# A change to a kernel

A Trainium2 kernel in Tile for eight cores. Each change is traced through the code before it is run; then its result is given, and at the end why.

## The inputs

From the reference program:

~~~python
D_MODEL = 2048
BATCH = 1
SEQ = 256
DEPTH = 1
HEAD_DIM = 128
MOBA_HEADS = 8
MOBA_BLOCK = 256
MOBA_TOPK = 3
MOBA_Q_CHUNK = 32
SB_HEADS = 8
SB_Q_BLOCK = 128
POOL_WINDOWS = (2, 4, 8, 16)
POOL_GROUPS = len(POOL_WINDOWS)
POOL_GROUP = 256
POOL_WIDTH = POOL_GROUP * POOL_GROUPS
MOBA_WIDTH = MOBA_HEADS * HEAD_DIM
SB_WIDTH = SB_HEADS * HEAD_DIM
N_BRANCH = 3
IN_WIDTH = 3 * MOBA_WIDTH + POOL_WIDTH + 3 * SB_WIDTH + N_BRANCH * D_MODEL
D_FF = -(-8 * D_MODEL // (3 * 256)) * 256
REL_BUCKETS = 32
REL_MAX_EXACT = 16
REL_MAX_DIST = 2048
EPS = 1e-6
NEG = -1e30
kernel_name = "hybrid_moba_pool_stickbreak_block"
_drawn_inputs = setup_float32
def setup_float32(seed: int = 0) -> dict:
    key = jax.random.key(0)
    ks = jax.random.split(key, 16)
    nrm = lambda k, shape, fan: jax.random.normal(k, shape, jnp.float32) * (fan ** -0.5)
    return {
        "x": jax.random.normal(ks[0], (BATCH, SEQ, D_MODEL), jnp.float32),
        "norm_mix": 1.0 + 0.02 * jax.random.normal(ks[1], (DEPTH, D_MODEL), jnp.float32),
        "norm_ffn": 1.0 + 0.02 * jax.random.normal(ks[2], (DEPTH, D_MODEL), jnp.float32),
        "w_in": nrm(ks[3], (DEPTH, D_MODEL, IN_WIDTH), D_MODEL),
        "w_pool": nrm(ks[4], (DEPTH, POOL_GROUPS, POOL_GROUP, POOL_GROUP), POOL_GROUP),
        "pool_scale": 1.0 + 0.02 * jax.random.normal(ks[5], (DEPTH, POOL_WIDTH), jnp.float32),
        "w_br_a": nrm(ks[6], (DEPTH, MOBA_WIDTH, D_MODEL), MOBA_WIDTH),
        "w_br_b": nrm(ks[7], (DEPTH, POOL_WIDTH, D_MODEL), POOL_WIDTH),
        "w_br_c": nrm(ks[8], (DEPTH, SB_WIDTH, D_MODEL), SB_WIDTH),
        "w_out": nrm(ks[9], (DEPTH, D_MODEL, D_MODEL), D_MODEL),
        "w_gate": nrm(ks[10], (DEPTH, D_MODEL, D_FF), D_MODEL),
        "w_up": nrm(ks[11], (DEPTH, D_MODEL, D_FF), D_MODEL),
        "w_down": nrm(ks[12], (DEPTH, D_FF, D_MODEL), D_FF),
        "rel_bias": 0.5 * jax.random.normal(ks[13], (MOBA_HEADS, REL_BUCKETS), jnp.float32),
        "norm_final": 1.0 + 0.02 * jax.random.normal(ks[14], (D_MODEL,), jnp.float32),
    }
def setup_float32(seed=0):
    import zlib
    import numpy as np
    out = dict(_drawn_inputs(seed))
    spreads = {}
    factors = {'norm_mix': 4.138, 'norm_ffn': 12.543, 'pool_scale': 6.064, 'norm_final': 7.749}
    for name, (base, spread) in spreads.items():
        noise = np.random.default_rng([zlib.crc32(name.encode()), seed]).standard_normal(out[name].shape)
        drawn = base * np.exp(spread * noise) if base else spread * noise
        out[name] = __import__('jax').numpy.asarray(drawn.astype(out[name].dtype))
    for name, factor in factors.items():
        out[name] = (out[name] * factor).astype(out[name].dtype)
    return out
def setup_inputs():
    return {k: jnp.asarray(v).astype(jnp.bfloat16) for k, v in setup_float32(0).items()}
~~~

## The kernel

This version passes the check below.

~~~python
import math
import ml_dtypes
import numpy as np
import concourse.bass as bass
import concourse.tile as tile
from concourse import mybir
BF = mybir.dt.bfloat16
F32 = mybir.dt.float32
AF = mybir.ActivationFunctionType
ALU = mybir.AluOpType
AX = mybir.AxisListType
ET = mybir.EngineType
A8 = ("core_a", "core_b", "hbm")
GROUPS = [list(range(8))]
D = 2048
EPS = 1e-6
NEG = -1e30
SCALE = 128 ** -0.5
RD = D ** -0.5
RSQ = "abs_reciprocal_sqrt_and_small"
def input_shard_spec():
    col = (None, None, A8)
    return {
        "w_br_a": col,
        "w_br_b": col,
        "w_br_c": col,
        "w_out": col,
        "w_gate": col,
        "w_up": col,
        "w_down": col,
        "norm_ffn": (None, A8),
        "norm_final": (A8,),
        "w_pool": (None, ("core_a", "core_b"), None, None),
        "pool_scale": (None, ("core_a", "core_b")),
        "rel_bias": (("core_b", "hbm"), None),
    }
def _bucket(d):
    n = np.maximum(d, 0)
    nf = np.maximum(n, 1).astype(np.float32)
    large = 16 + (np.log(nf / np.float32(16)) / np.float32(math.log(2048 / 16)) * 16).astype(np.int32)
    return np.where(n < 16, n, np.minimum(large, 31))
def _tables():
    dist = np.arange(384) - 127
    bias = np.zeros((34, 384), np.float32)
    ok = dist >= 0
    bias[_bucket(dist)[ok], np.arange(384)[ok]] = 1.0
    bias[32, 127] = NEG
    bias[33, ~ok] = NEG
    flags = np.zeros((8, 128, 32), np.float32)
    for c in range(8):
        fm = 1.0 if c < 4 else 0.0
        flags[c, :, 0] = fm
        flags[c, :, 1] = 1.0 - fm
        flags[c, :, 2] = -fm
        flags[c, :, 3] = fm - 1.0
        flags[c, 32, 4:6] = 1.0 - fm
        flags[c, 33, 4:6] = 1.0
        flags[c, :, 8:12] = np.arange(4) <= c // 2
        w = 2 << (c // 2)
        flags[c, :, 12] = 1.0 / w
        flags[c, :, 16:32] = w / np.minimum(np.arange(16) + (c % 2) * 128 + 1, w)
    return bias, flags
def kernel(tc, ins, outs):
    nc = tc.nc
    bf = ml_dtypes.bfloat16
    bias_np, flags_np = _tables()
    c_bias = nc.inline_tensor(bias_np.astype(bf), name="c_bias")
    c_flags = nc.inline_tensor(flags_np.reshape(1024, 32), name="c_flags")
    out = outs[0][0]
    from contextlib import ExitStack
    with ExitStack() as es:
        P = es.enter_context(tc.sbuf_pool(name="per", bufs=1))
        OV = es.enter_context(tc.sbuf_pool(name="ovl", bufs=1))
        T = es.enter_context(tc.sbuf_pool(name="tmp", bufs=2))
        ACC = es.enter_context(tc.psum_pool(name="acc", bufs=6))
        TP = es.enter_context(tc.psum_pool(name="tps", bufs=2))
        DR = es.enter_context(tc.tile_pool(name="drm", bufs=1, space=bass.MemoryType.DRAM))
        def acc(name):
            return ACC.tile([128, 512], F32, tag="acc", name=name)
        def tps(name, dt=F32):
            return TP.tile([128, 512 if dt == F32 else 1024], dt, tag="tp", name=name)
        yg = [P.tile([128, 8, 256], BF, name=f"yg{j}") for j in range(3)]
        mg = [[P.tile([128, 8, 128], BF, name=f"mg{t}{c}") for c in range(2)] for t in range(2)]
        hg = P.tile([128, 8, 2, 256], BF, name="hg")
        ssg = P.tile([128, 8, 2], F32, name="ssg")
        ag = [P.tile([128, 8, 256], BF, name=f"ag{i}") for i in range(5)]
        agh = P.tile([128, 8, 256], BF, name="agh")
        fin = P.tile([128, 8, 129], F32, name="fin")
        endc = (slice(0, 192), slice(192, 256))
        finB = [P.tile([128, 8, n], F32, name=f"finB{n}") for n in (97, 33)]
        n_sem = 3 + 4 + 4 + 1 + 6 + 3
        shared = [
            *(y[:] for y in yg), *(m[:] for mt in mg for m in mt), hg[:], ssg[:], *(a[:] for a in ag), agh[0:64], fin[:], *(f[:] for f in finB),
        ]
        g16 = P.tile([16, 128], BF, name="g16")
        idb = P.tile([128, 128], BF, name="idb")
        biasE = P.tile([34, 384], BF, name="biasE")
        relr = P.tile([32, 2], BF, name="relr")
        hold = P.tile([1, 1], BF, name="hold")
        pid = nc.sync.partition_id()
        pid_g = nc.gpsimd.partition_id()
        cc = es.enter_context(tc.collective(replica_groups=GROUPS, shared_outs=shared, sems=n_sem))
        es.enter_context(tc.manual_schedule(engines={ET.PE, ET.Activation, ET.DVE, ET.SP, ET.Pool}))
        sem_at = [0]
        def send(dst, src, pattern, acquire, behind=None):
            s = cc.sems[sem_at[0]]
            sem_at[0] += 1
            if behind is not None:
                nc.gpsimd.tensor_copy(hold[:], behind)
            inc = cc.remote_dma_broadcast_einops(dst, src, remote_sem=s, repeat=pattern)
            cc.wait_inc(s, inc, acquire=[acquire])
        AG = "R p f -> S p R f"
        stream = []
        def load(dst, src, ahead=2.6):
            i = nc.sync.dma_start(out=dst, in_=src)
            queued = 0.0
            for j in range(len(stream) - 1, -1, -1):
                if queued >= ahead or len(stream) - j > 7:
                    tc.add_manual_dep(
                        i.ins, stream[j][0].ins.name,
                        mybir.DependencyInfo(mybir.DependencyClass.Sync, mybir.DependencyReason.DATA),
                        reason="weights stream",
                    )
                    break
                queued += stream[j][1]
            stream.append((i, math.prod(dst.shape) * 2 / 330e3))
            return i
        xt = OV.tile([128, 2, D], BF, name="xt", offset=57344)
        wqkv = OV.tile([128, 16, 3, 256], BF, name="wqkv", offset=0)
        wgt = OV.tile([128, 16, 3, 256], BF, name="wgt", offset=24576)
        wu = OV.tile([128, 16, 256], BF, name="wu", offset=49152)
        wdn = OV.tile([128, 8, 5, 256], BF, name="wdn", offset=0)
        wgu2 = OV.tile([128, 16, 2, 448], BF, name="wgu2", offset=24576 + 4096)
        wbr = [OV.tile([128, 8, 256], BF, name=f"wbr{j}", offset=4096 * j) for j in range(3)]
        wout = OV.tile([128, 16, 256], BF, name="wout", offset=12288)
        wgu1 = OV.tile([128, 16, 2, 256], BF, name="wgu1", offset=74240)
        wdnh = OV.tile([128, 4, 256], BF, name="wdnh", offset=20480)
        wgh = OV.tile([128, 16, 2, 64], BF, name="wgh", offset=57344)
        xT = OV.tile([128, 16, 272], BF, name="xT", offset=65536)
        xh = OV.tile([128, 16, 144], BF, name="xh", offset=74240)
        obs = [OV.tile([128, 8, 256], BF, name=f"ob{t}", offset=65536 + 4096 * t) for t in range(2)]
        x_v = ins["x"][0].rearrange("(t p) d -> p t d", p=128)
        w_in = ins["w_in"][0]
        qkv_base = (pid // 4) * 4096 + (pid % 4) * 256
        w_qkv_v = w_in[:, bass.ds(qkv_base, 3072)].rearrange("(j p) (b c) -> p j b c", p=128, c=1024)[:, :, :, 0:256]
        w_u_v = w_in[:, bass.ds(3072 + (pid // 2) * 256, 256)].rearrange("(j p) c -> p j c", p=128)
        w_g_v = w_in[:, 7168:13312].rearrange("(j p) (b c) -> p j b c", p=128, c=2048)[:, :, :, bass.ds(pid * 256, 256)]
        for i in range(4):
            nc.scalar.dma_start(out=xt[:, :, 256 * i : 256 * i + 256], in_=x_v[:, :, 256 * i : 256 * i + 256])
            if i == 1:
                nc.scalar.dma_start(out=g16[:], in_=ins["norm_mix"][0].rearrange("(j p) -> j p", p=128))
        nc.gpsimd.memset(idb[:], 1.0)
        nc.gpsimd.affine_select(out=idb[:], in_=idb[:], pattern=[[-1, 128]], compare_op=ALU.is_equal, fill=0.0, base=0, channel_multiplier=1)
        load(wqkv[:, 0], w_qkv_v[:, 0], 4.5)
        load(wqkv[:, 1], w_qkv_v[:, 1], 4.5)
        flg = P.tile([128, 32], F32, name="flg")
        load(flg[:], c_flags[bass.ds(pid * 128, 128), :], 4.5)
        for k in range(2, 4):
            load(wqkv[:, k], w_qkv_v[:, k], 4.5)
        nc.scalar.dma_start(out=relr[:], in_=ins["rel_bias"].rearrange("h b -> b h"), allow_slow_non_contiguous=True)
        nc.scalar.dma_start(out=biasE[:], in_=c_bias[:, :])
        for i in range(1, 4):
            if i > 1:
                xc = slice(512 * i, 512 * i + 512)
                load(xt[:, :, xc], x_v[:, :, xc], 4.5)
            for k in range(4 * i, 4 * i + 4):
                load(wqkv[:, k], w_qkv_v[:, k], 4.5)
        nc.scalar.preload_act_table_set(RSQ)
        for i in range(2):
            load(wu[:, 8 * i : 8 * i + 8], w_u_v[:, 8 * i : 8 * i + 8])
        wpl = P.tile([128, 2, 256], BF, name="wpl")
        load(wpl[:], ins["w_pool"][0, 0].rearrange("(c p) n -> p c n", p=128))
        psc = P.tile([128, 2], BF, name="psc")
        load(psc[:], ins["pool_scale"][0].rearrange("(c p) -> p c", p=128), 4.5)
        for b in (1, 0, 2):
            for i in range(4):
                load(wgt[:, 4 * i : 4 * i + 4, b], w_g_v[:, 4 * i : 4 * i + 4, b])
        gff = P.tile([128, 2], BF, name="gff")
        gfr = P.tile([1, 256], BF, name="gfr")
        load(gfr[:], ins["norm_final"][:].unsqueeze(0), 4.5)
        load(gff[:], ins["norm_ffn"][0].rearrange("(c p) -> p c", p=128), 4.5)
        for j, n in ((2, "w_br_b"), (0, "w_br_a"), (1, "w_br_c")):
            for i in range(2):
                load(wbr[j][:, 4 * i : 4 * i + 4], ins[n][0].rearrange("(j p) c -> p j c", p=128)[:, 4 * i : 4 * i + 4])
        w_out_v = ins["w_out"][0].rearrange("(j p) c -> p j c", p=128)
        wg_v = ins["w_gate"][0].rearrange("(j p) c -> p j c", p=128)
        wup_v = ins["w_up"][0].rearrange("(j p) c -> p j c", p=128)
        def after(i, producer):
            tc.add_manual_dep(
                i.ins, producer.ins.name,
                mybir.DependencyInfo(mybir.DependencyClass.Sync, mybir.DependencyReason.DATA),
                reason="exchange before weights",
            )
        zer = P.tile([128, 512], BF, name="zer")
        nc.vector.memset(zer[:], 0.0)
        warm = acc("warm")
        for _ in range(5):
            nc.tensor.matmul(warm[:], zer[:, 0:128], zer[:], start=True, stop=True)
        onesf = P.tile([128, 128], F32, name="onesf")
        nc.vector.memset(onesf[:], 1.0)
        onesb = P.tile([128, 1], BF, name="onesb")
        nc.vector.memset(onesb[:], 1.0)
        nc.gpsimd.memset(zer[0:1, 256:384], 1.0)
        epst = P.tile([128, 1], F32, name="epst")
        nc.vector.memset(epst[:], EPS)
        seg = P.tile([128, 384], BF, name="seg")
        nc.vector.memset(seg[:], 1.0)
        nc.vector.memset(seg[:, 128:129], 0.0)
        idf = P.tile([128, 128], F32, name="idf")
        gT = P.tile([128, 16], F32, name="gT")
        gp = tps("gp", BF)
        nc.tensor.transpose(gp[:, 0:16], g16[:], idb[0:16, 0:16])
        nc.vector.tensor_copy(gT[:], gp[:, 0:16])
        nc.vector.tensor_copy(idf[:], idb[:])
        def rstd_of(ssum, n, name):
            r = P.tile([128, n], F32, name=name)
            nc.scalar.activation(r[:], ssum, AF.Abs_reciprocal_sqrt, bias=epst[:])
            return r
        def across(r, name):
            p = tps(name + "p")
            for t in range(2):
                dg = T.tile([128, 128], F32, name="dg")
                nc.vector.tensor_scalar(dg[:], idf[:], r[:, t : t + 1], None, ALU.mult)
                nc.tensor.matmul(p[:, t * 128 : t * 128 + 128], onesf[:], dg[:], start=True, stop=True)
            b = P.tile([128, 272], F32, name=name)
            nc.vector.tensor_copy(b[:, 16:272], p[:, 0:256])
            return b
        def two(b):
            return b[:, 16:272].unsqueeze(1).to_broadcast([128, 2, 256])
        def v2(ap):
            return ap.rearrange("p (c f) -> p c f", c=2)
        def mm(o, l, r, first, last):
            nc.tensor.matmul(o, l, r, start=first, stop=last, skip_group_check=True)
        ssx = P.tile([128, 2, 4], F32, name="ssx")
        q_ps, k_ps, v_ps = acc("q"), acc("k"), acc("v")
        def turn(j):
            tp = tps("xtp", BF)
            for kk in range(2):
                k = 2 * j + kk
                for t in range(2):
                    nc.tensor.transpose(tp[:, kk * 256 + t * 128 : kk * 256 + t * 128 + 128], xt[:, t, k * 128 : k * 128 + 128], idb[:])
            for kk in range(2):
                k = 2 * j + kk
                nc.vector.tensor_scalar(xT[:, k, 16:272], tp[:, kk * 256 : kk * 256 + 256], gT[:, k : k + 1], None, ALU.mult)
        def squares(i):
            for t in range(2):
                xs = xt[:, t, 512 * i : 512 * i + 512]
                junk = T.tile([128, 512], BF, tag="jk", name=f"jk{t}")
                nc.scalar.activation(junk[:], xs, AF.Square, scale=RD, accum_out=ssx[:, t, i : i + 1])
        def qkv(j):
            for kk in range(2):
                k = 2 * j + kk
                st, sp = k == 0, k == 15
                for b, ps in ((0, q_ps), (1, k_ps)):
                    for h in range(2):
                        mm(ps[:, h * 256 : h * 256 + 256], wqkv[:, k, b, h * 128 : h * 128 + 128], xT[:, k, 16:272], st and h == 0, sp)
                for t in range(2):
                    mm(v_ps[:, t * 256 : t * 256 + 256], xT[:, k, 16 + t * 128 : 144 + t * 128], wqkv[:, k, 2, :], st and t == 0, sp)
        relT = P.tile([34, 2], BF, name="relT")
        bv = DR.tile([2, 384], BF, name="bv")
        bvs = P.tile([2, 384], BF, name="bvs")
        msk = P.tile([128, 2, 384], BF, name="msk")
        def distances():
            nc.vector.tensor_scalar(relT[0:32, :], relr[:], flg[0:32, 0:1], None, ALU.mult)
            nc.vector.tensor_copy(relT[32:34, :], flg[32:34, 4:6])
            bvp = tps("bvp")
            nc.tensor.matmul(bvp[0:2, 0:384], relT[:], biasE[:], start=True, stop=True)
            nc.scalar.copy(bvs[:], bvp[0:2, 0:384])
            nc.gpsimd.dma_start(out=bv[:], in_=bvs[:])
        def masks():
            row = bv[0:1, :]
            skew = bass.AP(tensor=row.tensor, offset=row.offset, ap=[[1, 128], [384, 2], [1, 256]])
            nc.gpsimd.dma_start(out=msk[:, :, 128:384], in_=skew)
        nc.gpsimd.memset(xT[:, :, 0:16], 0.0)
        turn(0)
        nc.tensor.matmul(warm[:], zer[:, 0:128], zer[:], start=True, stop=True)
        for j in range(8):
            if j < 7:
                turn(j + 1)
            qkv(j)
            if j == 1:
                distances()
            if j == 3:
                masks()
            ks = slice(2 * j, 2 * j + 2)
            nc.gpsimd.tensor_copy(xh[:, ks, :], xT[:, ks, bass.ds((pid_g % 2) * 128, 144)])
            if j % 2:
                squares(j // 2)
        nc.gpsimd.tensor_copy(msk[:, :, 0:128], msk[:, :, 128:256])
        xo = P.tile([128, 2, 256], BF, name="xo")
        nc.gpsimd.tensor_copy(xo[:], xt[:, :, bass.ds(pid_g * 256, 256)])
        ss2 = P.tile([128, 2], F32, name="ss2")
        nc.vector.tensor_reduce(ss2[:], ssx[:], AX.X, ALU.add)
        rstd = rstd_of(ss2[:], 2, "rstd")
        rB = across(rstd, "rB")
        nc.gpsimd.memset(rB[:, 0:16], 0.0)
        rBh = P.tile([128, 144], F32, name="rBh")
        nc.gpsimd.tensor_copy(rBh[:], rB[:, bass.ds((pid_g % 2) * 128, 144)])
        qT = P.tile([128, 2, 256], BF, name="qT")
        kT = P.tile([128, 2, 256], BF, name="kT")
        vs = P.tile([128, 2, 256], BF, name="vs")
        nc.vector.tensor_tensor(qT[:], v2(q_ps[:]), two(rB), ALU.mult)
        nc.vector.tensor_tensor(kT[:, :, ::-1], v2(k_ps[:]), two(rB), ALU.mult)
        for t in range(2):
            nc.scalar.activation(vs[:, t, :], v_ps[:, t * 256 : t * 256 + 256], AF.Copy, scale=rstd[:, t : t + 1])
        nc.scalar.preload_act_table_set("natural_log_exp_and_others")
        u_ps = acc("u")
        def pool_in(ks):
            for k in ks:
                for c in range(2):
                    mm(u_ps[:, c * 144 : c * 144 + 144], wu[:, k, c * 128 : c * 128 + 128], xh[:, k, :], k == 0 and c == 0, k == 15)
        pT = P.tile([128, 2, 128], BF, name="pT")
        ysend = [P.tile([128, 256], BF, name=f"ys{j}") for j in range(3)]
        def pool_sum():
            uT = OV.tile([128, 2, 144], F32, name="uT", offset=74240 + 4608)
            nc.vector.tensor_tensor(uT[:], v2(u_ps[:, 0:288]), rBh[:].unsqueeze(1).to_broadcast([128, 2, 144]), ALU.mult)
            sums = [OV.tile([128, 2, 144], F32, name=f"sum{i}", offset=74240 + 4608 + 1152 * (i + 1)) for i in range(2)]
            cur, lo = uT, 0
            for j in range(4):
                d, new = 1 << j, sums[j % 2]
                lo += d
                on = flg[:, 8 + j : 9 + j].unsqueeze(2).to_broadcast([128, 2, 144 - lo])
                nc.gpsimd.tensor_tensor(new[:, :, lo:], cur[:, :, lo - d : 144 - d], on, ALU.mult)
                nc.gpsimd.tensor_tensor(new[:, :, lo:], new[:, :, lo:], cur[:, :, lo:], ALU.add)
                cur = new
            nc.gpsimd.tensor_tensor(cur[:, :, 16:32], cur[:, :, 16:32], flg[:, 16:32].unsqueeze(1).to_broadcast([128, 2, 16]), ALU.mult)
            yield
            nc.vector.scalar_tensor_tensor(pT[:], cur[:, :, 16:], flg[:, 12:13], uT[:, :, 16:], ALU.mult, ALU.subtract)
        def pool_y():
            yp = acc("yp")
            for o in range(2):
                for c in range(2):
                    mm(yp[:, o * 128 : o * 128 + 128], wpl[:, c, o * 128 : o * 128 + 128], pT[:, c, :], o == 0 and c == 0, c == 1)
            pscF = P.tile([128, 2], F32, name="pscF")
            nc.vector.tensor_copy(pscF[:], psc[:])
            for o in range(2):
                last_y = nc.vector.tensor_scalar(ysend[2][:, o * 128 : o * 128 + 128], yp[:, o * 128 : o * 128 + 128], pscF[:, o : o + 1], None, ALU.mult)
            send(yg[2][:], ysend[2][:], AG, yg[2][:])
            for i in range(4):
                ld = load(wout[:, 4 * i : 4 * i + 4], w_out_v[:, 4 * i : 4 * i + 4])
                if i == 0:
                    after(ld, last_y)
        fm, fs, nfm, nfs = (flg[:, i : i + 1] for i in range(4))
        parts = (slice(0, 128), slice(128, 384))
        s_ps, ab = [None, None], [None, None]
        def scores(h):
            s_ps[h] = s = acc("s")
            mm(s[:, 0:128], qT[:, h, 0:128], kT[:, h, 128:256], True, True)
            mm(s[:, 128:384], qT[:, h, 128:256], kT[:, h, :], False, True)
        def soft(h):
            zm = T.tile([128, 384], F32, name="zm")
            nc.vector.scalar_tensor_tensor(zm[:], s_ps[h][:, 0:384], SCALE, msk[:, h, :], ALU.mult, ALU.add)
            yield
            na = T.tile([128, 384], F32, name="na")
            nc.scalar.activation(na[:], zm[:], AF.Abs)
            yield
            nc.scalar.activation(na[:], na[:], AF.Exp, scale=-1.0)
            yield
            nc.scalar.activation(na[:], na[:], AF.Ln, bias=1.0)
            yield
            mx = T.tile([128, 2], F32, name="mx")
            for i, p in enumerate(parts):
                nc.vector.tensor_reduce(mx[:, i : i + 1], zm[:, p], AX.X, ALU.max)
                yield
            nb = T.tile([128, 2], F32, name="nb")
            nc.vector.tensor_scalar(nb[:], mx[:], nfm, None, ALU.mult)
            yield
            nc.vector.scalar_tensor_tensor(na[:], zm[:], 0.0, na[:], ALU.max, ALU.add)
            yield
            cum = T.tile([128, 384], F32, name="cum")
            nc.vector.tensor_tensor_scan(cum[:], seg[:], na[:], 0.0, ALU.mult, ALU.add)
            yield
            nc.vector.scalar_tensor_tensor(zm[:], cum[:], nfs, zm[:], ALU.mult, ALU.add)
            yield
            ssum = T.tile([128, 2], F32, name="ssum")
            for i, p in enumerate(parts):
                nc.scalar.activation(zm[:, p], zm[:, p], AF.Exp, bias=nb[:, i : i + 1], accum_out=ssum[:, i : i + 1])
                yield
            rs = T.tile([128, 2], F32, name="rs")
            nc.vector.tensor_scalar(rs[:], ssum[:], fm, fs, ALU.mult, ALU.add)
            yield
            nc.vector.reciprocal(rs[:], rs[:])
            yield
            ab[h] = T.tile([128, 384], BF, name="ab")
            for i, p in enumerate(parts):
                nc.vector.tensor_scalar(ab[h][:, p][:, ::-1], zm[:, p], rs[:, i : i + 1], None, ALU.mult)
                yield
        def mix_t(h):
            tp = tps("atp", BF)
            for i in range(3):
                nc.tensor.transpose(tp[:, i * 128 : i * 128 + 128], ab[h][:, i * 128 : i * 128 + 128], idb[:])
            aT = T.tile([128, 384], BF, name="aT")
            nc.vector.tensor_copy(aT[:], tp[:, 0:384])
            return aT
        def mix_y(h, aT):
            y = acc("y")
            mm(y[:, 0:256], vs[:, 0, h * 128 : h * 128 + 128], aT[:, 0:256], True, False)
            mm(y[:, 128:256], vs[:, 1, h * 128 : h * 128 + 128], aT[:, 256:384], False, True)
            nc.scalar.copy(ysend[h][:], y[:, 0:256])
            send(yg[h][:], ysend[h][:], AG, yg[h][:])
        sg = P.tile([128, 3, 2, 256], BF, name="sg")
        gz = OV.tile([128, 3, 2, 256], F32, name="gz", offset=57344)
        g_ps = {}
        def gates(b, c, ks=range(16)):
            if c == 0 and ks[0] == 0:
                g_ps[b] = acc("g")
            for k in ks:
                mm(g_ps[b][:, c * 256 : c * 256 + 256], wgt[:, k, b, c * 128 : c * 128 + 128], xT[:, k, 16:272], k == 0 and c == 0, k == 15)
        def gates_out(b):
            nc.vector.tensor_tensor(gz[:, b], v2(g_ps[b][:]), two(rB), ALU.mult)
        pool_in(range(0, 13))
        scores(0)
        scores(1)
        both = [soft(0), soft(1)]
        for _ in range(3):
            next(both[0])
        pool_in(range(13, 16))
        for n in range(16):
            for g in list(both):
                if next(g, "end") == "end":
                    both.remove(g)
                if n == 12 and g is both[0]:
                    gates(1, 0)
                    gates(1, 1)
                    gates(0, 0)
                    gates(0, 1, range(0, 9))
                    aT0 = mix_t(0)
            if n == 4:
                pooled = pool_sum()
                next(pooled)
        gates(0, 1, range(9, 12))
        mix_y(0, aT0)
        gates(0, 1, range(12, 16))
        gates(2, 0, range(0, 2))
        aT1 = mix_t(1)
        gates(2, 0, range(2, 6))
        next(pooled, None)
        mix_y(1, aT1)
        gates(2, 0, range(6, 11))
        pool_y()
        gates_out(1)
        gates_out(0)
        gates(2, 0, range(11, 16))
        nc.scalar.preload_act_table_set("sigmoid_and_others")
        for b in (1, 0):
            nc.scalar.activation(sg[:, b], gz[:, b], AF.Sigmoid)
        g2_ps = [g_ps[2], tps("g2t")]
        def last_gate(t, ks):
            for k in ks:
                o = g2_ps[0][:, 256:384] if t == 0 else g2_ps[1][:, 0:128]
                mm(o, wgt[:, k, 2, 128:256], xT[:, k, 16 + 128 * t : 144 + 128 * t], t == 1 and k == 0, k == 15)
        last_gate(0, range(16))
        nc.vector.tensor_tensor(gz[:, 2, 0], g2_ps[0][:, 0:256], rB[:, 16:272], ALU.mult)
        nc.vector.tensor_tensor(gz[:, 2, 1, 0:128], g2_ps[0][:, 256:384], rB[:, 16:144], ALU.mult)
        for c, ts in ((0, slice(0, 256)), (1, slice(0, 128))):
            nc.scalar.activation(sg[:, 2, c, ts], gz[:, 2, c, ts], AF.Sigmoid)
        gfb = P.tile([128, 256], BF, name="gfb")
        gfp = tps("gfp")
        nc.tensor.matmul(gfp[:, 0:256], zer[0:1, 256:384], gfr[:], start=True, stop=True)
        nc.scalar.copy(gfb[:], gfp[:, 0:256])
        gffF = P.tile([128, 2], F32, name="gffF")
        nc.vector.tensor_copy(gffF[:], gff[:])
        ms = [[P.tile([128, 128], BF, name=f"ms{t}{c}") for c in range(2)] for t in range(2)]
        hs = [[P.tile([128, 128], BF, name=f"hs{t}{c}") for c in range(2)] for t in range(2)]
        h2 = P.tile([128, 2, 2, 128], BF, name="h2")
        sss = P.tile([128, 2], F32, name="sss")
        sqs = []
        halves = (slice(0, 128), slice(128, 256))
        cut = halves
        rest = [(k, b, v) for k in range(4) for b, v in ((0, wg_v), (1, wup_v))]
        def load_rest(n, producer):
            for _ in range(n):
                k, b, v = rest.pop(0)
                s = slice(4 * k, 4 * k + 4)
                ld = load(wgu1[:, s, b], v[:, s, 0:256])
                if producer is not None:
                    after(ld, producer)
        load_rest(1, None)
        for t in range(2):
            ts = halves[t]
            ac = [acc("ac") for c in range(2)]
            for odd in range(2):
                for c in range(2):
                    for b in range(2):
                        if t == 0 and odd and c + b == 0:
                            last_gate(1, range(0, 6))
                        for r in range(odd, 8, 2):
                            mm(ac[c][:, b * 128 : b * 128 + 128], wbr[b][:, r, cut[c]], yg[odd][:, b * 4 + r // 2, ts], b + r == 0, r == 7)
            if t == 0:
                last_gate(1, range(6, 16))
                nc.vector.tensor_tensor(gz[:, 2, 1, 128:256], g2_ps[1][:, 0:128], rB[:, 144:272], ALU.mult)
                nc.scalar.activation(sg[:, 2, 1, 128:256], gz[:, 2, 1, 128:256], AF.Sigmoid)
                nc.scalar.preload_act_table_set(RSQ)
            bp = [acc("bp") for c in range(2)]
            tb = [T.tile([128, 2, 128], F32, tag=f"tb{c}", name=f"tb{c}") for c in range(2)]
            for c in range(2):
                for r in range(8):
                    mm(bp[c][:, 0:128], wbr[2][:, r, cut[c]], yg[2][:, r - r % 2 + t, cut[r % 2]], r == 0, r == 7)
                nc.vector.tensor_tensor(tb[c][:], v2(ac[c][:, 0:256]), sg[:, 0::2, c, ts], ALU.mult)
                if c == 0:
                    nc.vector.tensor_tensor(tb[c][:, 0], tb[c][:, 0], tb[c][:, 1], ALU.add)
            for c in range(2):
                if c == 1:
                    nc.vector.tensor_tensor(tb[c][:, 0], tb[c][:, 0], tb[c][:, 1], ALU.add)
                nc.vector.tensor_tensor(tb[c][:, 1], bp[c][:, 0:128], sg[:, 1, c, ts], ALU.mult)
                done = nc.vector.tensor_tensor(ms[t][c][:], tb[c][:, 0], tb[c][:, 1], ALU.add)
                send(mg[t][c][:], ms[t][c][:], AG, mg[t][c][:])
                if (t, c) == (0, 1):
                    load_rest(2, done)
        for t in range(2):
            h_ps = [acc("h") for c in range(2)]
            for c in range(2):
                mm(h_ps[c][:, 0:128], xo[:, t, cut[c]], idb[:], True, False)
            sq = T.tile([128, 2, 128], BF, tag="sq", name="sq")
            for c, odd in ((0, 0), (0, 1), (1, 0), (1, 1)) if t == 0 else ((0, 0), (1, 0), (0, 1), (1, 1)):
                o = h_ps[c][:, 0:128]
                for k in range(odd, 16, 2):
                    mm(o, wout[:, k, cut[c]], mg[t][odd][:, k // 2, :], False, k == 15)
                if not odd:
                    continue
                done = nc.vector.tensor_scalar(hs[t][c][:], o, gffF[:, c : c + 1], None, ALU.mult)
                send(hg[:, :, t, cut[c]], hs[t][c][:], AG, hg[:, :, t, cut[c]])
                nc.scalar.activation(sq[:, c, :], o, AF.Square, scale=RD)
                nc.scalar.copy(h2[:, c, t, :], o)
                if t == 0:
                    load_rest(1, done)
            sqs.append(sq)
        load_rest(len(rest), done)
        for i in range(4):
            s = slice(4 * i, 4 * i + 4)
            for b, v in ((0, wg_v), (1, wup_v)):
                ld = load(wgu2[:, s, b], v[:, s, 256:704])
        wd_v = ins["w_down"][0].rearrange("(r f) n -> r f n", f=704)
        wd5 = wd_v[:, 0:640, :].rearrange("r (i p) n -> p r i n", p=128)
        for i in range(3):
            load(wdn[:, :, i], wd5[:, :, i])
        gu_ps = {}
        def ffn_mm(tiles, hv, ks):
            for k in ks:
                for i in tiles:
                    w, off = (wgu1, i * 128) if i < 2 else (wgu2, (i - 2) * 128)
                    first = i not in gu_ps
                    if first:
                        gu_ps[i] = acc("gu")
                    for b in range(2):
                        if hv is None:
                            o = v2(gu_ps[i][:, b * 256 : b * 256 + 256])
                            m = hg[:, k // 2, :, cut[k % 2]]
                        else:
                            o = gu_ps[i][:, b * 256 + hv * 128 : b * 256 + hv * 128 + 128]
                            m = hg[:, k // 2, hv, cut[k % 2]]
                        mm(o, w[:, k, b, off : off + 128], m, first and b == 0, k == 15)
        def ffn_out(i):
            ps = gu_ps[i]
            gzf = T.tile([128, 256], F32, tag="gz", name="fgz")
            nc.vector.tensor_tensor(gzf[:], ps[:, 0:256], rB2[:, 16:272], ALU.mult)
            sl = T.tile([128, 256], BF, name="fsl")
            nc.scalar.activation(sl[:], gzf[:], AF.Silu)
            uz = T.tile([128, 256], BF, name="fuz")
            nc.vector.tensor_tensor(uz[:], ps[:, 256:512], rB2[:, 16:272], ALU.mult)
            a = T.tile([128, 256], BF, name="fa")
            done = nc.vector.tensor_tensor(a[:], sl[:], uz[:], ALU.mult)
            send(ag[i][:], a[:], AG, ag[i][:], None)
            if i == 3:
                after(load(wdn[:, :, i], wd5[:, :, i]), done)
            if i == 4:
                for hf in (slice(0, 4), slice(4, 8)):
                    after(load(wdn[:, hf, i], wd5[:, hf, i]), done)
                for e in range(2):
                    load(wdnh[64 * e : 64 * e + 64], wd_v[e::2, 640:704, :].rearrange("r p n -> p r n"))
        ffn_mm((0, 1), 0, (0, 2, 4, 6, 1, 3, 5, 7))
        sp_ = tps("ssp")
        for t in range(2):
            for c in range(2):
                mm(sp_[:, t : t + 1], sqs[t][:, c, :], onesb[:], t == 0 and c == 0, c == 1)
        nc.vector.tensor_copy(sss[:], sp_[:, 0:2])
        send(ssg[:], sss[:], AG, ssg[:])
        for i in range(4):
            s = slice(4 * i, 4 * i + 4)
            nc.gpsimd.tensor_copy(wgh[:, s], wgu2[:, s, :, 384:448])
        ffn_mm((0, 1), 1, (0, 2, 4, 6, 1, 3, 5, 7))
        for ks in (range(8, 12), range(12, 16)):
            for t in range(2):
                ffn_mm((0, 1), t, ks)
        st2 = P.tile([128, 2], F32, name="st2")
        nc.vector.tensor_reduce(st2[:], ssg[:].rearrange("p r t -> p t r"), AX.X, ALU.add)
        r2 = rstd_of(st2[:], 2, "r2")
        nc.scalar.preload_act_table_set("silu_and_others")
        rB2 = across(r2, "rB2")
        ffn_out(0)
        ffn_out(1)
        ffn_mm((2, 3), None, range(0, 12))
        ps = acc("gu")
        def half_mm(ks):
            for k in ks:
                nc.tensor.matmul(
                    v2(ps[:, 0:256]), wgh[:, k].rearrange("p b c -> p (b c)"),
                    hg[:, k // 2, :, (k % 2) * 128 : (k % 2) * 128 + 128], start=k == 0, stop=k == 15,
                )
        half_mm(range(0, 12))
        ffn_mm((2, 3), None, range(12, 16))
        ffn_out(2)
        ffn_out(3)
        half_mm(range(12, 16))
        gzf = T.tile([128, 256], F32, tag="gz", name="fgz")
        nc.vector.tensor_tensor(gzf[0:64, :], ps[0:64, 0:256], rB2[0:64, 16:272], ALU.mult)
        sl = T.tile([128, 256], BF, name="fsl")
        nc.scalar.activation(sl[0:64, :], gzf[0:64, :], AF.Silu)
        uz = T.tile([128, 256], BF, name="fuz")
        nc.vector.tensor_tensor(uz[0:64, :], ps[64:128, 0:256], rB2[64:128, 16:272], ALU.mult)
        a = T.tile([128, 256], BF, name="fa")
        done = nc.vector.tensor_tensor(a[0:64, :], sl[0:64, :], uz[0:64, :], ALU.mult)
        send(agh[0:64], a[0:64, :], AG, agh[0:64])
        nc.sync.dma_start(out=agh[64:128, 0:8:2, :], in_=agh[0:64, 1:8:2, :])
        ffn_mm((4,), None, range(16))
        ffn_out(4)
        nc.scalar.preload_act_table_set(RSQ)
        def residual(d_ps, t, cs):
            for c in range(2):
                lo, hi = max(cs.start, 128 * c), min(cs.stop, 128 * c + 128)
                if lo < hi:
                    mm(d_ps[:, lo - cs.start : hi - cs.start], h2[:, c, t, :], idb[:, lo - 128 * c : hi - 128 * c], lo == cs.start, False)
        def down(d_ps, t, cs, tiles):
            o = d_ps[:, 0 : cs.stop - cs.start]
            for i in tiles:
                if i == 5:
                    for r in range(4):
                        mm(o, agh[:, 2 * r, halves[t]], wdnh[:, r, cs], False, r == 3)
                else:
                    for r in range(8):
                        mm(o, ag[i][:, r, halves[t]], wdn[:, r, i, cs], False, False)
        def ship(d_ps, cs, dst, name):
            n = cs.stop - cs.start
            fsd = P.tile([128, n // 2 + 1], F32, name=name)
            nc.vector.tensor_tensor(fsd[:, 0 : n // 2].bitcast(BF), d_ps[:, 0:n], gfb[:, cs], ALU.mult)
            junk = T.tile([128, 256], F32, tag="f1k", name="fjk")
            done = nc.scalar.activation(junk[:, 0:n], d_ps[:, 0:n], AF.Square, scale=RD, accum_out=fsd[:, n // 2 : n // 2 + 1])
            send(dst[:], fsd[:], AG, dst[:])
            return done
        part = ((0, slice(0, 256), fin), (1, slice(0, 192), finB[0]), (1, slice(192, 256), finB[1]))
        d = [acc("d") for _ in part]
        def go(p, tiles):
            t, cs, dst = part[p]
            if 0 in tiles:
                residual(d[p], t, cs)
            down(d[p], t, cs, tiles)
            if tiles[-1] == 5:
                return ship(d[p], cs, dst, f"fsd{p}")
        for p, tiles in ((0, (0, 1, 2)), (1, (0, 1, 2)), (0, (3,)), (1, (3,)), (2, range(4)), (0, (4, 5)), (1, (4, 5)), (2, (4, 5))):
            done = go(p, tiles)
        sfA = P.tile([128, 1], F32, name="sfA")
        nc.vector.tensor_reduce(sfA[:], fin[:, :, 128:129].rearrange("p r o -> p o r"), AX.X, ALU.add)
        rfA = rstd_of(sfA[:], 1, "rfA")
        for hlf in range(2):
            rsl = slice(hlf * 4, hlf * 4 + 4)
            nc.vector.tensor_scalar(obs[0][:, rsl, :], fin[:, rsl, 0:128].bitcast(BF), rfA[:], None, ALU.mult)
        for hlf in range(2):
            i = nc.sync.dma_start(out=out[0:128, hlf * 1024 : hlf * 1024 + 1024], in_=obs[0][:, 4 * hlf : 4 * hlf + 4, :].rearrange("p r c -> p (r c)"))
            after(i, done)
        sfB = P.tile([128, 2], F32, name="sfB")
        nc.vector.tensor_reduce(sfB[:, 0:1], finB[0][:, :, 96:97].rearrange("p r o -> p o r"), AX.X, ALU.add)
        nc.vector.tensor_scalar(sfB[:, 0:1], sfB[:, 0:1], EPS, None, ALU.add)
        nc.vector.tensor_reduce(sfB[:, 1:2], finB[1][:, :, 32:33].rearrange("p r o -> p o r"), AX.X, ALU.add)
        rfB = P.tile([128, 1], F32, name="rfB")
        nc.scalar.activation(rfB[:], sfB[:, 1:2], AF.Abs_reciprocal_sqrt, bias=sfB[:, 0:1])
        for q, eng in ((0, nc.sync), (2, nc.scalar), (1, nc.sync), (3, nc.sync)):
            rsl = slice(2 * q, 2 * q + 2)
            for c in range(2):
                o, i_ = obs[1][:, rsl, endc[c]], finB[c][:, rsl, 0 : (endc[c].stop - endc[c].start) // 2].bitcast(BF)
                if q == 2 or (q == 0 and c == 1):
                    nc.scalar.activation(o, i_, AF.Copy, scale=rfB[:])
                else:
                    nc.vector.tensor_scalar(o, i_, rfB[:], None, ALU.mult)
            eng.dma_start(out=out[128:256, q * 512 : q * 512 + 512], in_=obs[1][:, rsl, :].rearrange("p r c -> p (r c)"))
~~~

## The check

Each version is built for the chip and then run in the instruction-level simulator with its race detector on. The run must end, and the outputs must be finite and agree with the reference within bounds. A version can fail by a data race, a semaphore race, a deadlock, NaN or inf, wrong values, a read of memory that it has not written, or a refusal by the build. The simulator fills memory that was never written with NaN and refuses most reads of bytes that still belong to an earlier tile. Tile gives a tile its slot at its first write; tiles of one tag take their slots in the order in which the code first writes them, while other ready work may be reordered; a deadlock over slots is found when the kernel is built.

## Change 1, to the kernel above

~~~diff
--- before.py
+++ after.py
@@ -4,6 +4,9 @@
 import concourse.bass as bass
 import concourse.tile as tile
 from concourse import mybir
+from concourse.libnrt import PhysicalAddress as PA
+from concourse.libnrt import get_dma_mask_from_physical
+from concourse.replica_groups import logical_to_physical_core_id
 BF = mybir.dt.bfloat16
 F32 = mybir.dt.float32
 AF = mybir.ActivationFunctionType
@@ -85,12 +88,11 @@
         ssg = P.tile([128, 8, 2], F32, name="ssg")
         ag = [P.tile([128, 8, 256], BF, name=f"ag{i}") for i in range(5)]
         agh = P.tile([128, 8, 256], BF, name="agh")
-        fin = P.tile([128, 8, 129], F32, name="fin")
-        endc = (slice(0, 192), slice(192, 256))
-        finB = [P.tile([128, 8, n], F32, name=f"finB{n}") for n in (97, 33)]
-        n_sem = 3 + 4 + 4 + 1 + 6 + 3
+        fin = [P.tile([128, 8, 256], BF, name=f"fin{t}") for t in range(2)]
+        ssf = [P.tile([128, 8, 1], F32, name=f"ssf{t}") for t in range(2)]
+        n_sem = 3 + 4 + 4 + 1 + 6 + 4
         shared = [
-            *(y[:] for y in yg), *(m[:] for mt in mg for m in mt), hg[:], ssg[:], *(a[:] for a in ag), agh[0:64], fin[:], *(f[:] for f in finB),
+            *(y[:] for y in yg), *(m[:] for mt in mg for m in mt), hg[:], ssg[:], *(a[:] for a in ag), agh[0:64], *(f[:] for f in fin + ssf),
         ]
         g16 = P.tile([16, 128], BF, name="g16")
         idb = P.tile([128, 128], BF, name="idb")
@@ -589,7 +591,7 @@
         rB2 = across(r2, "rB2")
         ffn_out(0)
         ffn_out(1)
-        ffn_mm((2, 3), None, range(0, 12))
+        ffn_mm((2, 3), None, range(0, 8))
         ps = acc("gu")
         def half_mm(ks):
             for k in ks:
@@ -597,7 +599,9 @@
                     v2(ps[:, 0:256]), wgh[:, k].rearrange("p b c -> p (b c)"),
                     hg[:, k // 2, :, (k % 2) * 128 : (k % 2) * 128 + 128], start=k == 0, stop=k == 15,
                 )
-        half_mm(range(0, 12))
+        half_mm(range(0, 8))
+        ffn_mm((2, 3), None, range(8, 12))
+        half_mm(range(8, 12))
         ffn_mm((2, 3), None, range(12, 16))
         ffn_out(2)
         ffn_out(3)
@@ -629,46 +633,46 @@
                 else:
                     for r in range(8):
                         mm(o, ag[i][:, r, halves[t]], wdn[:, r, i, cs], False, False)
-        def ship(d_ps, cs, dst, name):
-            n = cs.stop - cs.start
-            fsd = P.tile([128, n // 2 + 1], F32, name=name)
-            nc.vector.tensor_tensor(fsd[:, 0 : n // 2].bitcast(BF), d_ps[:, 0:n], gfb[:, cs], ALU.mult)
+        fss = [P.tile([128, 1], F32, name=f"fss{t}") for t in range(2)]
+        fsd = [P.tile([128, 256], BF, name=f"fsd{t}") for t in range(2)]
+        def ship(t):
             junk = T.tile([128, 256], F32, tag="f1k", name="fjk")
-            done = nc.scalar.activation(junk[:, 0:n], d_ps[:, 0:n], AF.Square, scale=RD, accum_out=fsd[:, n // 2 : n // 2 + 1])
-            send(dst[:], fsd[:], AG, dst[:])
-            return done
-        part = ((0, slice(0, 256), fin), (1, slice(0, 192), finB[0]), (1, slice(192, 256), finB[1]))
-        d = [acc("d") for _ in part]
-        def go(p, tiles):
-            t, cs, dst = part[p]
-            if 0 in tiles:
-                residual(d[p], t, cs)
-            down(d[p], t, cs, tiles)
-            if tiles[-1] == 5:
-                return ship(d[p], cs, dst, f"fsd{p}")
-        for p, tiles in ((0, (0, 1, 2)), (1, (0, 1, 2)), (0, (3,)), (1, (3,)), (2, range(4)), (0, (4, 5)), (1, (4, 5)), (2, (4, 5))):
-            done = go(p, tiles)
-        sfA = P.tile([128, 1], F32, name="sfA")
-        nc.vector.tensor_reduce(sfA[:], fin[:, :, 128:129].rearrange("p r o -> p o r"), AX.X, ALU.add)
-        rfA = rstd_of(sfA[:], 1, "rfA")
-        for hlf in range(2):
-            rsl = slice(hlf * 4, hlf * 4 + 4)
-            nc.vector.tensor_scalar(obs[0][:, rsl, :], fin[:, rsl, 0:128].bitcast(BF), rfA[:], None, ALU.mult)
-        for hlf in range(2):
-            i = nc.sync.dma_start(out=out[0:128, hlf * 1024 : hlf * 1024 + 1024], in_=obs[0][:, 4 * hlf : 4 * hlf + 4, :].rearrange("p r c -> p (r c)"))
-            after(i, done)
-        sfB = P.tile([128, 2], F32, name="sfB")
-        nc.vector.tensor_reduce(sfB[:, 0:1], finB[0][:, :, 96:97].rearrange("p r o -> p o r"), AX.X, ALU.add)
-        nc.vector.tensor_scalar(sfB[:, 0:1], sfB[:, 0:1], EPS, None, ALU.add)
-        nc.vector.tensor_reduce(sfB[:, 1:2], finB[1][:, :, 32:33].rearrange("p r o -> p o r"), AX.X, ALU.add)
-        rfB = P.tile([128, 1], F32, name="rfB")
-        nc.scalar.activation(rfB[:], sfB[:, 1:2], AF.Abs_reciprocal_sqrt, bias=sfB[:, 0:1])
-        for q, eng in ((0, nc.sync), (2, nc.scalar), (1, nc.sync), (3, nc.sync)):
-            rsl = slice(2 * q, 2 * q + 2)
-            for c in range(2):
-                o, i_ = obs[1][:, rsl, endc[c]], finB[c][:, rsl, 0 : (endc[c].stop - endc[c].start) // 2].bitcast(BF)
-                if q == 2 or (q == 0 and c == 1):
-                    nc.scalar.activation(o, i_, AF.Copy, scale=rfB[:])
+            nc.scalar.activation(junk[:], d[t][:, 0:256], AF.Square, scale=RD, accum_out=fss[t][:])
+            nc.vector.tensor_tensor(fsd[t][:], d[t][:, 0:256], gfb[:], ALU.mult)
+        d = [acc("d") for _ in range(2)]
+        full = slice(0, 256)
+        for t in range(2):
+            residual(d[t], t, full)
+        for tiles in ((0, 1, 2), (3,), (4,), (5,)):
+            for t in range(2):
+                down(d[t], t, full, tiles)
+                if tiles == (5,):
+                    ship(t)
+        sems = cc.sems[sem_at[0] : sem_at[0] + 4]
+        moves = []
+        for t in range(2):
+            moves += [(ssf[t], fss[t], sems[2 * t]), (fin[t], fsd[t], sems[2 * t + 1])]
+        for arm in tc.SwitchCoreId([ET.Pool], n=128):
+            rank, first = arm.logical % 8, arm.logical - arm.logical % 8
+            to = PA.from_phys(logical_to_physical_core_id(first))
+            arrive = 0
+            for r in range(8):
+                src = logical_to_physical_core_id(first + r)
+                arrive += get_dma_mask_from_physical(src, to.phys).bit_count()
+            mask = get_dma_mask_from_physical(arm.pa.phys, to.phys)
+            for dst, src, sem in moves:
+                cc.remote_dma(dst[:, rank, :], src[:], remote_sem=sem, pid=to.pnc, routing_id=to.rid, dma_engine_mask=mask)
+                if rank == 0:
+                    cc.wait_inc(sem, arrive, acquire=[dst[:]])
+        for t in range(2):
+            sf = P.tile([128, 1], F32, name=f"sf{t}")
+            nc.vector.tensor_reduce(sf[:], ssf[t][:].rearrange("p r o -> p o r"), AX.X, ALU.add)
+            rf = rstd_of(sf[:], 1, f"rf{t}")
+            for q in range(4):
+                rsl = slice(q * 2, q * 2 + 2)
+                if q == 3:
+                    nc.scalar.activation(obs[t][:, rsl, :], fin[t][:, rsl, :], AF.Copy, scale=rf[:])
                 else:
-                    nc.vector.tensor_scalar(o, i_, rfB[:], None, ALU.mult)
-            eng.dma_start(out=out[128:256, q * 512 : q * 512 + 512], in_=obs[1][:, rsl, :].rearrange("p r c -> p (r c)"))
+                    nc.vector.tensor_scalar(obs[t][:, rsl, :], fin[t][:, rsl, :], rf[:], None, ALU.mult)
+                eng = nc.scalar if q == 3 else nc.sync
+                eng.dma_start(out=out[t * 128 : t * 128 + 128, q * 512 : q * 512 + 512], in_=obs[t][:, rsl, :].rearrange("p r c -> p (r c)"))
~~~

### Trace

Step 1. The diff in order.
- Imports: `PA`, `get_dma_mask_from_physical`, `logical_to_physical_core_id`.
- Tiles: `fin` [128,8,129] F32 and two `finB` become `fin[t]` [128,8,256] BF and `ssf[t]` [128,8,1] F32; `n_sem` goes from 21 to 22; `shared` lists `fin + ssf`.
- FFN: k 8..11 of tiles 2 and 3, and of `half_mm`, move behind `half_mm(range(0, 8))`.
- Down: three `acc("d")` banks become two; `ship(t)` fills `fss[t]` and `fsd[t]`.
- Exchange: three `send` broadcasts become `cc.remote_dma` inside `tc.SwitchCoreId([ET.Pool], n=128)`, with four semaphores.
- Tail: per t a reduce, a rstd, four scaled pieces into `obs[t]` and four output DMAs; `after(i, done)` on the output is gone.

Step 2. Semaphore count. `send` is called 3 times for yg, 4 for mg, 4 for hg, 1 for ssg, and 6 for ag[0..4] with agh: 18. `cc.sems[18:22]` holds 4, and 18 + 4 = 22 = `n_sem`. `sems[2*t]` takes 0 and 2, `sems[2*t+1]` takes 1 and 3, so each move has its own.

Step 3. Space. Removed per partition: 4128 + 3104 + 1056 for the receivers and 516 + 388 + 132 for the senders, 9324 bytes. Added: 2·4096 + 2·32 + 2·4 + 2·512 = 9288 before padding. Growth is nil or small.

Step 4. FFN order. Does `ps = acc("gu")` between k=7 and k=8 break an accumulation? At k=0, `gu_ps[2]` and `gu_ps[3]` take banks, then `ps` at its own k=0. Every acc tile is [128,512] F32 = 2048 bytes, one bank. `half_mm` starts at k=0 in its own bank, so its start flag clears no bits of tiles 2 or 3. Middle trip k=8: `first` is False because `gu_ps` holds the tile. Last trip k=15: stop in both. Each k in 0..15 is visited once: 0-7, 8-11, 12-15. First-write order stays gu2, gu3, ps, gu4. Nothing is lost.

Step 5. Slots. From gu2 on the tag writes gu2, gu3, ps, gu4, d0, d1: six with `bufs=6`. Earlier gu0 and gu1 are read by `ffn_out(0)` and `ffn_out(1)` before these need more room. The third d is gone, so pressure falls.

Step 6. Down sums. `residual(d[t], t, full)`: c=0 has lo=0, hi=128 and start True; c=1 has lo=128, hi=256 and start False. The Trainium skill's PSUM page says a start clears bits over the bank, and the columns 128..255 are then overwritten with their bits clear, which is the wanted residual. Tiles 0, 1, 2, then 3, then 4, then 5 each add 8 matmuls, with tile 5 adding 4 over 128 rows; r=3 stops. Each t owns a bank. The sum covers the same ten-and-a-half tile set as before.

Step 7. `ship(t)`. ACT reads `d[t]` with Square into `junk` and `fss[t]`; DVE reads `d[t]` and `gfb` into `fsd[t]`. Could both readers be in one bank at once? Simultaneous reads collide on silicon, but the pair is on one tile, and Tile serialises same-bank pairs of two engines. Only one DVE operand is PSUM, and the BF output is in SBUF. That question closes.

Step 8. Who writes what the tail reads? Take t=0. The reader is `nc.vector.tensor_reduce(sf[:], ssf[t][:]...)`, outside the switch, on every core. The only writer is `cc.remote_dma(dst[:, rank, :], src[:], ..., pid=to.pnc, routing_id=to.rid, ...)`. `to = PA.from_phys(logical_to_physical_core_id(first))`, with `first = arm.logical - arm.logical % 8`.
- Core 0: rank 0, first 0, writes slot 0 on core 0.
- Core 1: rank 1, first 0, writes slot 1 on core 0, not on core 1.
- Core 4: rank 4, writes slot 4 on core 0.
- Core 7: rank 7, writes slot 7 on core 0.
So core 0 gets slots 0..7 of `ssf` and `fin`. Cores 1..7 get none. The old code used `send` with the pattern `"R p f -> S p R f"`, which delivered to every core.

Step 9. Waits. `if rank == 0: cc.wait_inc(sem, arrive, acquire=[dst[:]])`. On core 0, `arrive` sums the mask popcounts of all eight sources, so the wait needs every source's increments and no subset meets it, provided an engine contributes one increment. The lines that define that increment are left out. Rank 0 sends its own part before each wait, and the other ranks have no `cc.wait_inc` there, so a cycle of cores is unlikely. Cores 1..7 have no wait and no arrival.

Step 10. Can another line fill `fin` or `ssf` on cores 1..7? A search finds only the allocation, the `shared` list, `moves` and the tail reads. No memset exists. No condition on rank guards the tail: reduce, `rstd_of`, four scales and the output DMAs run on all eight cores. On core 1, the first read of `ssf[0]` takes 8 floats per partition from bytes never written, and the simulator holds NaN there. That NaN would pass through the reduce into `rf`, then into `obs[0]` and `out`.

Step 11. Is the output of cores 1..7 meant to be ignored? The printed lines give no output spec; `out = outs[0][0]` is written whole by each core. If only core 0 were looked at and unwritten reads were tolerated, the result would be right. The stated check names a read of memory not written as a failure.

Step 12. Remaining places. `obs[t]` covers 65536..73727, over `xT` whose readers finished in the gates phase, and clear of `wdn` (0..20479), `wdnh` and `h2`. Scaled slices: q=0..2 on DVE and q=3 on ACT, rows 0-1, 2-3, 4-5, 6-7, each 2·256 = 512 columns of the output. Last trip t=1, q=3: rows 128..255, columns 1536..2047. Shapes match. The 128 arms give 16 rank-0 arms with `wait_inc` on the same semaphore; how the builder counts calls in exclusive arms is not printed.

Step 13. Weighing. The arithmetic, banks, slots and semaphore numbers hold. The strongest fault is schedule-free: seven of eight cores read `ssf` and `fin`, which nothing writes there. It should be met first as a read of unwritten memory at the reduce of `ssf[0]`, with NaN as its downstream form. The doubt is whether only the gathering core is judged.

Verdict before the run: it reads memory that it has not written, or goes out of bounds (chance of passing: 32 in 100).

### Result

The version read memory that it had not written, or went out of bounds.

~~~text
concourse.bass_interp.WorkerFailure: Worker process crashed during simulation: 2 (exit code 1), 5 (exit code 1), 7 (exit code 1)
Worker 2 raised RuntimeError: Attempt to read data for sbuf tensor ssf0_128 (id: 23) accessed memory that's uninitialized
(The other workers' errors are in this exception's `raised`, and on stderr.)
~~~

## Why change 1 failed

Another version passed the same check. Against the failing version:

~~~diff
--- before.py
+++ after.py
@@ -274,6 +274,8 @@
             skew = bass.AP(tensor=row.tensor, offset=row.offset, ap=[[1, 128], [384, 2], [1, 256]])
             nc.gpsimd.dma_start(out=msk[:, :, 128:384], in_=skew)
         nc.gpsimd.memset(xT[:, :, 0:16], 0.0)
+        for f in fin + ssf:
+            nc.gpsimd.memset(f[:], 0.0)
         turn(0)
         nc.tensor.matmul(warm[:], zer[:, 0:128], zer[:], start=True, stop=True)
         for j in range(8):
~~~

The rule comes from the message and the code: on a simulated core an instruction such as `nc.vector.tensor_reduce` may not read SBUF bytes that nothing wrote there.

In every arm, `to = PA.from_phys(logical_to_physical_core_id(first))` aims `cc.remote_dma(dst[:, rank, :], ...)` at rank 0. Core 0 therefore receives eight slots of `ssf` and `fin`, and cores 1 to 7 receive none. The tail is not guarded by rank.

After the join, a reader waits for the largest count that any arm announced, and the join pads the arms that announced less. The wait thus opens on a non-gathering core without data. `nc.vector.tensor_reduce(sf[:], ssf[t][:]...)` then reads `ssf0`, as worker 2 reports. The removed `send(dst[:], fsd[:], AG, dst[:])` delivered to all eight cores.

The repair adds `for f in fin + ssf:` with `nc.gpsimd.memset(f[:], 0.0)`. It silences the check and sends no more data. Cores 1 to 7 now compute `rf` near 1000 from EPS = 1e-6 and scale zeros, so their `out` is zero. Because that version passes, the comparison evidently does not need their output.

On a chip the failing version would have cores 1 to 7 scale leftover bytes into their own `out`, while core 0's result would stay complete. For the output that is judged, only the checker objects; no chip run was made.

The trace in hindsight. The forecast was right, by the real cause: steps 8 and 10 decided it.

Step 6 is false in "the same ten-and-a-half tile set": tiles 0 to 4 plus a half tile make five and a half, 5·128 + 64 = 704 rows per rank.

Step 9 is false in "Cores 1..7 have no wait": the tail follows the join and waits for the largest announced count, padded on those cores. As to "Rank 0 sends its own part before each wait": `cc.wait_inc` there executes nothing, and the readers wait after the join.

The passing version settles step 11's doubt: zeros on cores 1 to 7 are accepted. Step 12 left the count over arms open; the largest over the arms is used. Step 9's increment per engine rested on lines left out. No second fault was named.

To carry over. When a broadcast to all cores is replaced by sends to one core, list for each core who writes the receive buffers, and check that every later reader outside the switch is either restricted to the receiving core or has bytes written locally. A satisfied wait does not show that data arrived on that core.
